# A change to a kernel

A Trainium2 kernel in Tile. Each change is traced through the code before it is run; then its result is given, and at the end why.

## The inputs

From the reference program:

~~~python
D_MODEL = 1024
BATCH = 1
SEQ = 256
DEPTH = 2
N_A_LAYERS = DEPTH // 2
N_B_LAYERS = DEPTH - N_A_LAYERS
N_DENSE = (DEPTH + 1) // 2
N_MOE = DEPTH // 2
CONV_K = 31
N_HEADS = 16
HEAD_DIM = D_MODEL // N_HEADS
MOBA_BLOCK = 256
MOBA_TOPK = 3
Q_CHUNK = 32
D_FF = ((8 * D_MODEL // 3 + 255) // 256) * 256
N_EXPERTS = 8
TOP_K_EXPERTS = 2
D_FF_EXPERT = 7 * D_MODEL // 2
ALPHA = (2.0 * DEPTH) ** 0.25
BETA = (8.0 * DEPTH) ** -0.25
LN_EPS = 1e-5
NEG_INF = -1e30
ADA_INIT = 0.5
kernel_name = "yoco_conformer_moba_deepnorm_moe"
_drawn_inputs = setup_inputs
def setup_inputs(seed: int = 0) -> dict:
    key = jax.random.key(seed)
    ks = jax.random.split(key, 32)
    D = D_MODEL
    def nrm(k, shape, std):
        return jax.random.normal(k, shape, dtype=jnp.float32) * std
    return {
        "x": nrm(ks[0], (BATCH, SEQ, D), 1.0),
        "c": nrm(ks[1], (BATCH, D), 1.0),
        "ada_w": nrm(ks[2], (DEPTH, D, 6 * D), ADA_INIT * D ** -0.5),
        "ada_b": nrm(ks[3], (DEPTH, 6 * D), 0.01),
        "ln_g": 1.0 + nrm(ks[4], (DEPTH, 2, D), 0.05),
        "ln_b": nrm(ks[5], (DEPTH, 2, D), 0.01),
        "conv_in_w": nrm(ks[6], (N_A_LAYERS, D, 2 * D), D ** -0.5),
        "conv_in_b": nrm(ks[7], (N_A_LAYERS, 2 * D), 0.01),
        "conv_dw_w": nrm(ks[8], (N_A_LAYERS, CONV_K, D), CONV_K ** -0.5),
        "conv_dw_b": nrm(ks[9], (N_A_LAYERS, D), 0.01),
        "conv_norm_g": 1.0 + nrm(ks[10], (N_A_LAYERS, D), 0.05),
        "conv_norm_b": nrm(ks[11], (N_A_LAYERS, D), 0.01),
        "conv_out_w": nrm(ks[12], (N_A_LAYERS, D, D), BETA * D ** -0.5),
        "conv_out_b": nrm(ks[13], (N_A_LAYERS, D), 0.01),
        "kv_ada_w": nrm(ks[14], (D, 2 * D), ADA_INIT * D ** -0.5),
        "kv_ada_b": nrm(ks[15], (2 * D,), 0.01),
        "w_kv": nrm(ks[16], (D, 2 * D), D ** -0.5),
        "w_q": nrm(ks[17], (N_B_LAYERS, D, D), D ** -0.5),
        "w_o": nrm(ks[18], (N_B_LAYERS, D, D), BETA * D ** -0.5),
        "ffn_w13": nrm(ks[19], (N_DENSE, D, 2 * D_FF), D ** -0.5),
        "ffn_w2": nrm(ks[20], (N_DENSE, D_FF, D), BETA * D_FF ** -0.5),
        "router_w": nrm(ks[21], (N_MOE, D, N_EXPERTS), D ** -0.5),
        "router_b": nrm(ks[22], (N_MOE, N_EXPERTS), 0.01),
        "moe_w13": nrm(ks[23], (N_MOE, N_EXPERTS, D, 2 * D_FF_EXPERT), D ** -0.5),
        "moe_w2": nrm(ks[24], (N_MOE, N_EXPERTS, D_FF_EXPERT, D), BETA * D_FF_EXPERT ** -0.5),
    }
def setup_inputs(seed=0):
    import zlib
    import numpy as np
    out = dict(_drawn_inputs(seed))
    spreads = {}
    factors = {'ada_b': 3.382,
     'conv_in_b': 5.185,
     'conv_dw_b': 4.795,
     'conv_norm_g': 2.732,
     'conv_norm_b': 20.804,
     'conv_out_b': 3.24,
     'kv_ada_b': 5.922,
     'router_b': 3.058}
    for name, (base, spread) in spreads.items():
        noise = np.random.default_rng([zlib.crc32(name.encode()), seed]).standard_normal(out[name].shape)
        drawn = base * np.exp(spread * noise) if base else spread * noise
        out[name] = jnp.asarray(drawn.astype(out[name].dtype))
    for name, factor in factors.items():
        out[name] = (out[name] * factor).astype(out[name].dtype)
    return out
~~~

## The kernel

This version passes the check below. Parts that the changes do not touch are left out, as marked.

~~~python
import math
from contextlib import ExitStack
import numpy as np
import concourse.bass as bass
import concourse.tile as tile
from concourse import mybir
from concourse.masks import make_identity
from concourse._compat import with_exitstack
F32 = mybir.dt.float32
F32R = mybir.dt.float32r
I32 = mybir.dt.int32
U32 = mybir.dt.uint32
AF = mybir.ActivationFunctionType
ALU = mybir.AluOpType
AX = mybir.AxisListType
P = 128
D = 1024
KB = D // P
S = 256
NT = S // P
CK = 31
H = 16
DH = 64
FF = 2816
NE = 8
FE = 3584
CAP = 128
ALPHA = (2.0 * 2) ** 0.25
EPS = 1e-5
SLOPES = [2.0 ** (-8.0 * (h + 1) / H) for h in range(H)]
MASKED = 2.56e32
_INS = ["x", "c", "ada_w", "ada_b", "ln_g", "ln_b", "conv_in_w", "conv_in_b", "conv_dw_w", "conv_dw_b",
        "conv_norm_g", "conv_norm_b", "conv_out_w", "conv_out_b", "kv_ada_w", "kv_ada_b", "w_kv", "w_q",
        "w_o", "ffn_w13", "ffn_w2", "router_w", "router_b", "moe_w13", "moe_w2"]
_STREAMED = ("ada_w", "kv_ada_w", "conv_in_w", "conv_out_w", "ffn_w13", "ffn_w2", "w_kv", "w_q", "w_o", "moe_w13",
             "moe_w2")
TILES = 453
class Weight:
    def __init__(self, stream, order, name, *idx, c0=0):
        self.stream, self.order, self.name, self.idx, self.c0 = stream, order, name, idx, c0
    def part(self, c0):
        return Weight(self.stream, self.order, self.name, *self.idx, c0=self.c0 + c0)
    def tile(self, r0, n, c0, width):
        t = self.order.setdefault((self.name, self.idx, r0, n, self.c0 + c0, width), len(self.order))
        return self.stream[t].rearrange("p (k n) -> p k n", k=n)
def packed(inputs, order):
    assert len(order) == TILES
    out = np.empty((TILES, P, 2048), np.float32)
    for (name, idx, r0, n, c0, width), t in order.items():
        w = inputs[name]
        for i in idx:
            w = w[i]
        out[t] = w[r0:r0 + n * P, c0:c0 + width].reshape(n, P, width).transpose(1, 0, 2).reshape(P, 2048)
    return out
CONV_VECTOR = (((0, 0, CK), (2, 0, CK)), ((4, 0, CK), (5, 11, CK), (7, 27, CK)))
FIRST = 2
SPLIT_POOL = ("ci2_0", "ci4_0", )
LN_ADD = ((1, 1),)
CONV_POOL = ((1, 0, CK), (3, 0, CK), (5, 0, 11))
CONV_TENSOR = ((6, 0, CK), (7, 0, 27))
@with_exitstack
def build(ctx: ExitStack, tc: tile.TileContext, a: dict, dbg: dict | None = None):
    nc = tc.nc
    cpool = ctx.enter_context(tc.tile_pool(name="cpool", bufs=1))
    wraw = ctx.enter_context(tc.tile_pool(name="wraw", bufs=6))
    wsp = ctx.enter_context(tc.tile_pool(name="wsp", bufs=3))
    act = ctx.enter_context(tc.tile_pool(name="act", bufs=1))
    tmp = ctx.enter_context(tc.tile_pool(name="tmp", bufs=2))
    small = ctx.enter_context(tc.tile_pool(name="small", bufs=2))
    psum = ctx.enter_context(tc.tile_pool(name="psum", bufs=4, space=bass.MemoryType.PSUM))
    def dump(name, ap):
        if dbg is not None and name in dbg:
            nc.sync.dma_start(dbg[name], ap)
    def after(*ins):
        stack = ExitStack()
        for i in ins:
            stack.enter_context(tc.issue_after(i.ins))
        return stack
    def mmps(name):
        return psum.tile([P, 512], F32, tag="mm", name=name, bufs=3)
    def accps(name):
        return psum.tile([P, 512], F32, tag="acc", name=name)
    def sideps(name):
        return psum.tile([P, 512], F32, tag="side", name=name, bufs=1)
    crows = small.tile([KB, P], F32, tag="crows", name="crows", bufs=1)
    nc.sync.dma_start(crows[:], a["c"][0].rearrange("(k p) -> k p", p=P))
    dwrows = tmp.tile([124, 2, P], F32, tag="g32", name="dwrows")
    nc.scalar.dma_start(dwrows[:], a["conv_dw_w"][0].rearrange("j (k p) -> (j k) p", p=P)
                        .rearrange("(u r) p -> r u p", u=2))
    ident = cpool.tile([P, P], F32, name="ident")
    make_identity(nc, ident)
    onesr = cpool.tile([P, P], F32R, name="ones")
    nc.vector.tensor_scalar(onesr[:], ident[:], 0.0, 1.0, op0=ALU.mult, op1=ALU.add)
    ones = onesr[:].bitcast(F32)
    eps = cpool.tile([P, 1], F32, name="eps")
    nc.gpsimd.memset(eps[:], EPS)
    ps = mmps("ps_c")
    nc.tensor.transpose(ps[:, :KB], crows[:], ident[:KB, :KB])
    cact = cpool.tile([P, KB], F32, name="cact")
    nc.scalar.activation(cact[:], ps[:, :KB], AF.Sigmoid)
    nc.vector.tensor_tensor(cact[:], cact[:], ps[:, :KB], op=ALU.mult)
    crep = cpool.tile([P, KB, 32], F32, name="crep")
    nc.vector.tensor_copy(crep[:], cact[:, :, None].to_broadcast([P, KB, 32]))
    rows = tmp.tile([104, P], F32, tag="h32", name="rows")
    off = 0
    for nm, n in (("conv_in_b", 16), ("conv_dw_b", 8), ("conv_norm_g", 8), ("conv_norm_b", 8), ("ln_g", 32),
                  ("ln_b", 32)):
        ap = a[nm]
        dims = " ".join(f"d{i}" for i in range(len(ap.shape)))
        nc.scalar.dma_start(rows[off:off + n, :], ap.rearrange(f"{dims} -> ({dims})").rearrange("(k p) -> k p", p=P))
        off += n
    dwT = cpool.tile([P, CK * KB], F32, name="dwT")
    ps = mmps("ps_dw")
# ... lines 114 to 116 left out
    C_IN_B, C_DW_B, C_NG, C_NB, C_LNG, C_LNB = 0, 16, 24, 32, 40, 72
    xtm = act.tile([P, NT, D], F32, tag="xtm", name="xtm")
    def columns():
        cols = cpool.tile([P, 104], F32, name="cols")
        ps = mmps("ps_cols")
        nc.tensor.transpose(ps[:, :104], rows[:], ident[:104, :104])
        nc.vector.tensor_copy(cols[:], ps[:, :104])
        return cols
    spare = {"cout1": ("ab", 2), "cout2": ("ab", 2), "cout3": ("big0", 1), "e2_0_256": ("cd", 4), "eu0_1024_0": ("cd", 4), "eu0_1024_1": ("xtm", 1)}
    def load(src, shape, name, parts=1):
        if name in spare:
            tag, bufs = spare.pop(name)
            t = act.tile([P] + list(shape), F32, tag=tag, name=name, bufs=bufs)
        else:
            t = wraw.tile([P] + list(shape), F32, tag="raw", name=name)
        n = shape[0] // parts
        for i in range(parts):
            last_load[:] = [nc.sync.dma_start(t[:, i * n:(i + 1) * n], src[:, i * n:(i + 1) * n])]
        return t
    last_load = []
    last_split, last_mm, last_norm, last_gt = [], [], [], []
    def split(raw, shape, name, spare=False, parts=1, gates=(), sub=None):
        if spare:
            hi, lo = [act.tile([P] + list(shape), F32R, tag="cd", name=f"{name}_{u}", bufs=4) for u in "hl"]
        else:
            hi = wsp.tile([P] + list(shape), F32R, tag="whi", name=name + "_h")
            lo = wsp.tile([P] + list(shape), F32R, tag="wlo", name=name + "_l")
        n = shape[0] // parts
        for i in range(parts):
            ks = slice(i * n, (i + 1) * n)
            with after(*(gates[i] if gates else ())):
                ia = nc.scalar.activation(hi[:, ks], raw[:, ks], AF.Copy)
                iv = (sub or nc.vector).tensor_tensor(lo[:, ks], raw[:, ks], hi[:, ks].bitcast(F32), op=ALU.subtract)
        last_split[:] = [ia, iv]
        return hi, lo
    def wtile(src, shape, name, spare=False, parts=1, gates=()):
        return split(load(src, shape, name, 1 if gates else parts), shape, name, spare, parts, gates,
                     nc.gpsimd if name in SPLIT_POOL else None)
    def mm3(out, l, r, start, stop):
        (lh, ll), (rh, rl) = l, r
        nc.tensor.matmul(out, lh, rh, start=start, stop=False)
        nc.tensor.matmul(out, ll, rh, start=False, stop=False)
        return nc.tensor.matmul(out, lh, rl, start=False, stop=stop)
    class Ada:
        def __init__(self, w, b, name):
            self.w, self.b, self.name, self.k, self.raw, self.sum = w, b, name, [0, 0], {}, {}
            self.ps = sideps(name + "_ps")
        def fetch(self, h, n=KB // 2):
            for q in range(self.k[h], min(KB // 2, self.k[h] + n)):
                if (h, q) not in self.raw:
                    self.raw[h, q] = load(self.w.tile(q * 2 * P, 2, h * D, D), [2, D], f"{self.name}_w{h}{q}",
                                              2 if (self.name, q) == ("e00", 3) else 1)
        def step(self, h, n=KB // 2):
            self.fetch(h, n)
            for q in range(self.k[h], min(KB // 2, self.k[h] + n)):
                raw = self.raw.pop((h, q))
                for j in range(2):
                    for g in range(4):
                        nc.tensor.matmul(self.ps[32 * g:32 * g + 32, h * 256:(h + 1) * 256], crep[:, 2 * q + j, :],
                                         raw[:, j, g * 256:(g + 1) * 256], start=(q == 0 and j == 0),
                                         stop=(q == KB // 2 - 1 and j == 1))
            self.k[h] = min(KB // 2, self.k[h] + n)
        def vstep(self, h, n=KB // 2):
            self.fetch(h, n)
            for q in range(self.k[h], min(KB // 2, self.k[h] + n)):
                raw = self.raw.pop((h, q))
                for j in range(2):
                    w, c = raw[:, j, :], cact[:, 2 * q + j:2 * q + j + 1]
                    if h not in self.sum:
                        self.sum[h] = tmp.tile([P, D], F32, tag="gm", name=f"{self.name}_s{h}"), q
# ... lines 187 to 191 left out
        def done(self, h):
            self.step(h)
            if h in self.sum:
                s, q = self.sum.pop(h)
                for g in range(4):
                    nc.tensor.matmul(self.ps[32 * g:32 * g + 32, h * 256:(h + 1) * 256], ones[:, :32],
                                     s[:, g * 256:(g + 1) * 256], start=(q == 0), stop=True)
            bias = tmp.tile([P, 256], F32, tag="adab", name=f"{self.name}_b{h}", bufs=2)
            nc.sync.dma_start(bias[:], self.b[h * D:(h + 1) * D].rearrange("(g n) -> g n", g=4)[:, None, :]
                              .to_broadcast([4, 32, 256]))
            e = small.tile([P, 256], F32, tag="adae", name=f"{self.name}_e{h}", bufs=2)
            nc.vector.tensor_tensor(e[:], self.ps[:, h * 256:(h + 1) * 256], bias[:], op=ALU.add)
            return e
    def ada_cols(e, name, bank=mmps):
        c = small.tile([P, KB], F32, tag="adac", name=name + "_c", bufs=9)
        ps = bank(name + "_tr")
        for m in range(2):
            nc.tensor.transpose(ps[:, m * P:(m + 1) * P], e[:, m * P:(m + 1) * P], ident[:])
        nc.vector.tensor_copy(c[:].rearrange("p (g m) -> p g m", g=4),
                              ps[:, :2 * P].rearrange("p (m g r) -> p g m r", m=2, g=4)[:, :, :, 0])
        return c
    def row_parts(e, name, bank=mmps, part=True):
        if part:
            hi, lo = [tmp.tile([P, 256], F32R, tag="adab", name=f"{name}_{u}", bufs=2) for u in "hl"]
            nc.vector.tensor_copy(hi[:], e[:])
            nc.vector.tensor_tensor(lo[:], e[:], hi[:].bitcast(F32), op=ALU.subtract)
        for g in range(4):
            ps = bank(f"{name}_ps{g}")
            gs = slice(32 * g, 32 * g + 1)
            if part:
                nc.tensor.matmul(ps[:, :256], onesr[gs, :], hi[gs, :], start=True, stop=False)
                nc.tensor.matmul(ps[:, :256], onesr[gs, :], lo[gs, :], start=False, stop=True)
            else:
                nc.tensor.matmul(ps[:, :256], ones[gs, :], e[gs, :], start=True, stop=True)
            yield slice(g * 256, (g + 1) * 256), ps[:, :256]
    def gate_row(e, name, bank=mmps, part=True):
        r = act.tile([P, D], F32, tag="grow", name=name, bufs=1)
        for sl, ps in row_parts(e, name, bank, part):
            nc.scalar.activation(r[:, sl], ps, AF.Copy, bias=1.0)
        return r
    def row_bcast(src, name, tag="row", bufs=2):
        r = act.tile([P, D], F32, tag=tag, name=name, bufs=bufs)
        nc.sync.dma_start(r[:], src[None, :].to_broadcast([P, D]))
        return r
    def affine(sc, sh, ln, name):
        A = small.tile([P, KB], F32, tag="affA", name=name + "_A", bufs=4)
        B = small.tile([P, KB], F32, tag="affB", name=name + "_B", bufs=4)
# ... lines 239 to 248 left out
    def pair8(name, tag, shape=(KB, S)):
        n = {"ab": 2, "cd": 4}[tag]
        return [act.tile([P] + list(shape), F32R, tag=tag, name=f"{name}_{u}", bufs=n) for u in "hl"]
    def to_dmajor(src, name):
        pss = [accps(f"{name}_tr{q}") for q in range(KB // 2)]
        for t in range(NT):
            for q in range(KB // 2):
                for j in range(2):
                    k = 2 * q + j
                    tr = nc.tensor.transpose(pss[q][:, j * S + t * P:j * S + (t + 1) * P],
                                             src[:, t, k * P:(k + 1) * P], ident[:])
        last_mm[:] = [tr]
        return pss
    def modulate(pss, aff, name, tag):
        (A, B), (hh, hl) = aff, tag if isinstance(tag, tuple) else pair8(name, tag)
        for q, ps in enumerate(pss):
            h32 = tmp.tile([P, 2, S], F32, tag="h32", name=f"{name}_f{q}")
# ... lines 266 to 274 left out
    def rstd_of(var, name, n=1, out=None):
        w = small.tile([P, 3, n], F32, tag=f"lnw{n}", name=name + "_w")
        v, t, r = w[:, 0], w[:, 1], w[:, 2]
        nc.scalar.activation(t, var, AF.Sqrt, bias=eps[:, 0:1])
# ... lines 279 to 288 left out
    def post_ln(acc, G, XB, name, hook=None):
        xhat = act.tile([P, NT, D], F32, tag="big0", name=name)
        for t in range(NT):
            st = small.tile([P, 2, 6], F32, tag="bnst", name=f"{name}_st{t}")
# ... lines 293 to 300 left out
            mv = small.tile([P, 2], F32, tag="bnmv", name=f"{name}_mv{t}")
# ... lines 302 to 306 left out
            nmr = small.tile([P, 1], F32, tag="bnnm", name=f"{name}_nm{t}")
# ... lines 308 to 314 left out
    def ln_rows(ln):
        l, i = divmod(ln, 2)
        return row_bcast(a["ln_g"][l, i], f"lng{ln}"), row_bcast(a["ln_b"][l, i], f"lnb{ln}")
    def next_xb(xhat, rows, name):
        xb = act.tile([P, NT, D], F32, tag="xtm", name=name)
# ... lines 320 to 329 left out
        return xb
    def rows_tm(acc, tiles, nrows):
        for t in range(NT):
            ts = slice(t * P, (t + 1) * P)
            for n in range(2):
                cs = slice(n * 512, (n + 1) * 512)
                for r0, (gh, gl, b0), (wh, wl) in tiles:
                    for j in range(2):
                        last_mm[:] = [mm3(acc[t][n][:], (gh[:, b0 + j, ts], gl[:, b0 + j, ts]), (wh[:, j, cs], wl[:, j, cs]),
                            r0 + j * P == 0, r0 + j * P == nrows - P)]
    def row_tile(w, r0, name, spare=False):
        return wtile(w.tile(r0, 2, 0, D), [2, D], f"{name}{r0}", spare)
    def proj_tm(hT, w, name, behind=()):
        acc = [[accps(f"{name}_a{t}{n}") for n in range(2)] for t in range(NT)]
        tiles = [(q * 2 * P, (hT[0], hT[1], 2 * q), w[q] if isinstance(w, list) else row_tile(w, q * 2 * P, name))
                 for q in range(KB // 2)]
        for i, part in enumerate((tiles[:1], tiles[1:2], tiles[2:])):
            with after(*behind[i:i + 1]):
                rows_tm(acc, part, D)
        return acc
    def coltile(w, c0, width, q, name, parts=1, gates=()):
        if f"{name}_{q}" in early:
            return early.pop(f"{name}_{q}")
        n = 2048 // width
        return wtile(w.tile(q * n * P, n, c0, width), [n, width],
                     f"{name}_{q}", parts=parts, gates=gates)
    early = {}
    def colchunk(w, c0, width, name, lead=(), parts=1):
        return list(lead) + [coltile(w, c0, width, q, name, parts) for q in range(len(lead), KB * width // 2048)]
    def dmajor(ps, tiles, hT):
        k0 = 0
        for wh, wl in tiles:
            n = wh.shape[1]
            for f in range(2 * len(ps)):
                out = ps[f // 2][:, f % 2 * S:(f % 2 + 1) * S]
                fs = slice(f * P, (f + 1) * P)
                for k in range(n):
                    low = hT[1][(k0 + k) // 4][:, (k0 + k) % 4, :] if isinstance(hT[1], list) else hT[1][:, k0 + k, :]
                    mm3(out, (wh[:, k, fs], wl[:, k, fs]), (hT[0][:, k0 + k, :], low),
                        k0 + k == 0 and f % 2 == 0, k0 + k == KB - 1 and f % 2 == 1)
            k0 += n
    ab = a["ada_b"]
    def weight(name, *idx, c0=0):
        return Weight(a["stream"], a["order"], name, *idx, c0=c0)
    def ada_group(l, g, name):
        return Ada(weight("ada_w", l, c0=g * 2048), ab[l, g * 2048:(g + 1) * 2048], name)
    dgs = {}
    def tap_w(i, j):
        return dwT[:, j * KB + i:j * KB + i + 1]
    def conv_diag(i, u):
        dgs[i, u] = act.tile([P, 16, P], F32, tag="cd", name=f"dg{i}_{u}", bufs=4)
        for j in range(16 * u, min(dict((b, e) for b, _, e in CONV_TENSOR)[i], 16 * u + 16)):
            nc.scalar.activation(dgs[i, u][:, j % 16, :], ident[:], AF.Copy, scale=tap_w(i, j))
    win = weight("conv_in_w", 0)
    def in_cols(t):
        return (D if t % 2 == 0 else 0) + t // 2 * 256
    conv_diag(CONV_TENSOR[0][0], 0)
    conv_diag(CONV_TENSOR[0][0], 1)
    e00 = ada_group(0, 0, "e00")
    e00.step(1, 3)
    nc.sync.dma_start(xtm[:], a["x"][0].rearrange("(t p) d -> p t d", p=P))
    e00.step(1)
    cols = columns()
    xps = to_dmajor(xtm, "x")
    c00c = ada_cols(e00.done(1), "c00c")
    A = small.tile([P, KB], F32, tag="affA", name="aff0_A", bufs=4)
    nc.vector.tensor_scalar(A[:], c00c[:], 1.0, None, op0=ALU.add)
    hs = (act.tile([P, KB, S], F32R, tag="big0", name="hs0_h"),
          [tmp.tile([P, KB // 2, S], F32R, tag="gm", name=f"hs0_l{u}") for u in range(2)])
    _, (la, _) = modulate(xps, (A, None), "hs0", hs)
    with after(la):
        conv_diag(CONV_TENSOR[1][0], 0)
    wfirst = []
    for t in range(FIRST):
        if t:
            e00.fetch(0, 3)
        wfirst += colchunk(win, in_cols(t), 256, f"ci{t}", parts=1 if t else 2)
    c00h = ada_cols(e00.done(0), "c00h", sideps)
    hT, behind = modulate(xps, (A, c00h), "h0", "ab")
    shp = small.tile([P, KB, 2], F32R, tag="shp", name="shp", bufs=1)
    nc.vector.tensor_copy(shp[:, :, 0], c00h[:])
    ishp = nc.vector.tensor_tensor(shp[:, :, 1], c00h[:], shp[:, :, 0].bitcast(F32), op=ALU.subtract)
    psfirst = []
    for t in range(FIRST):
        psfirst.append(mmps(f"cip{t}"))
        dmajor([psfirst[-1]], wfirst[t:t + 1], hs)
    psr = sideps("shw")
    for t, (wh, wl) in enumerate(wfirst):
        for k in range(KB):
            for u, w in enumerate((wh, wl)):
                nc.tensor.matmul(psr[0:2, t * 256:(t + 1) * 256], shp[:, k, :], w[:, k, :], start=(t == k == u == 0),
                                 stop=(t == FIRST - 1 and k == KB - 1 and u == 1))
    shr = tmp.tile([P, FIRST * 256], F32, tag="g32", name="shr")
# ... lines 423 to 426 left out
    cin = small.tile([P, FIRST, 2], F32, tag="cin", name="cin", bufs=1)
    for t in range(FIRST):
        b0 = C_IN_B + in_cols(t) // P
        nc.vector.tensor_tensor(cin[:, t, :], psc[:, 2 * t:2 * t + 2], cols[:, b0:b0 + 2], op=ALU.add)
    U = act.tile([P, KB, S + CK - 1], F32, tag="big0", name="U")
    nc.gpsimd.memset(U[:, :, 0:CK - 1], 0.0)
    def conv_vector(grp):
        dst, ps = {}, [accps(f"cvv{i}") for i, _, _ in grp]
        for u, (i, j0, j1) in enumerate(grp):
            dst[i] = dw[:, i, :] if j0 == 0 else tmp.tile([P, S], F32, tag="g32", name=f"cp{i}")[:]
        for j in range(CK):
            for u, (i, j0, j1) in enumerate(grp):
                part = ps[u][:, :S]
                if j == j0:
                    nc.vector.tensor_scalar(part, U[:, i, j:j + S], tap_w(i, j),
                                            cols[:, C_DW_B + i:C_DW_B + i + 1] if j == 0 else None, op0=ALU.mult,
                                            **({"op1": ALU.add} if j == 0 else {}))
                elif j0 < j < j1:
                    nc.vector.scalar_tensor_tensor(part if j < j1 - 1 else dst[i], U[:, i, j:j + S], tap_w(i, j), part,
                                                   op0=ALU.mult, op1=ALU.add)
        return dst
    conv_last, conv_evac = [], []
    def conv_pool(i, j0, j1):
        nc.scalar.activation(dw[:, i, :], U[:, i, j0:j0 + S], AF.Identity, scale=tap_w(i, j0),
                             bias=cols[:, C_DW_B + i:C_DW_B + i + 1])
        for b0 in range(j0 + 1, j1, 4):
            pr = tmp.tile([P, 4, S], F32, tag="gm", name=f"pr{i}_{b0}")
            for j in range(b0, min(j1, b0 + 4)):
                ia = nc.scalar.activation(pr[:, j - b0, :], U[:, i, j:j + S], AF.Copy, scale=tap_w(i, j))
                iv = nc.gpsimd.tensor_tensor(dw[:, i, :], dw[:, i, :], pr[:, j - b0, :], op=ALU.add)
                conv_last[:] = [ia, iv]
    def conv_tensor(i, j0, j1):
        ps = mmps(f"cv{i}")
        for j in range(j0, j1):
            nc.tensor.matmul(ps[:, :S], dgs[i, j // 16][:, j % 16, :], U[:, i, j:j + S], start=(j == j0),
                             stop=(j == j1 - 1))
        conv_evac[:] = [nc.scalar.activation(dw[:, i, :], ps[:, :S], AF.Identity, bias=cols[:, C_DW_B + i:C_DW_B + i + 1])]
    def in_tile(t):
        b0 = C_IN_B + in_cols(t) // P
        if t < FIRST:
            return psfirst[t], [cin[:, t, f:f + 1] for f in range(2)]
        with after(*(behind if t > FIRST else [ishp])):
            w = colchunk(win, in_cols(t), 256, f"ci{t}", parts=1)
        ps = mmps(f"cip{t}")
        dmajor([ps], w, hT)
        return ps, [cols[:, b0 + f:b0 + f + 1] for f in range(2)]
    for ch in range(4):
        ps, bias = in_tile(2 * ch)
        sg = tmp.tile([P, 2, S], F32, tag="h32", name=f"sg{ch}")
        for j in range(2):
            nc.scalar.activation(sg[:, j, :], ps[:, j * S:(j + 1) * S], AF.Sigmoid, bias=bias[j])
        ps, bias = in_tile(2 * ch + 1)
        for j in range(2):
            nc.vector.scalar_tensor_tensor(U[:, ch * 2 + j, CK - 1:], ps[:, j * S:(j + 1) * S], bias[j], sg[:, j, :],
                                           op0=ALU.add, op1=ALU.mult)
        if ch == 0:
            dw = act.tile([P, KB, S], F32, tag="cd", name="dw", bufs=4)
    for i, j0, j1 in CONV_POOL:
        conv_pool(i, j0, j1)
    parts = {}
    for grp in CONV_VECTOR:
        parts.update(conv_vector(grp))
    with after(*last_load):
        bout = row_bcast(a["conv_out_b"][0], "bout")
        lnr = ln_rows(0)
    e01 = ada_group(0, 1, "e01")
    e01.step(0)
    e01.step(1, 2)
    conv_tensor(*CONV_TENSOR[0])
    conv_diag(CONV_TENSOR[1][0], 1)
    conv_tensor(*CONV_TENSOR[1])
    e01_0 = e01.done(0)
    for i, j0, j1 in (p for grp in CONV_VECTOR for p in grp):
        if j0:
            conv_last.append(nc.vector.tensor_tensor(dw[:, i, :], dw[:, i, :], parts[i], op=ALU.add))
    dump("U", U[:, :, CK - 1:])
    dump("dw", dw[:])
    wout = []
    for q in range(KB // 2):
        raw = load(weight("conv_out_w", 0).tile(q * 2 * P, 2, 0, D), [2, D], f"cout{q}")
        with after(*conv_last, *(conv_evac if q else ())):
            wout.append(split(raw, [2, D], f"cout{q}", q == 3, sub=nc.gpsimd))
    bst = small.tile([P, NT, KB // 2, 6], F32, tag="cnst", name="cn_st", bufs=1)
    trs = []
    for i, k0 in enumerate((0, 2, 4, 6)):
        ps = mmps(f"cn_tr{k0}")
        for t in range(NT):
            for j in range(2):
                tr = nc.tensor.transpose(ps[:, t * S + j * P:t * S + (j + 1) * P], dw[:, k0 + j, t * P:(t + 1) * P], ident[:])
        for t in range(NT):
            nc.vector.bn_stats(bst[:, t, i, :], ps[:, t * S:(t + 1) * S])
        trs.append(tr)
    mv = small.tile([P, NT, 2], F32, tag="cnmv", name="cn_mv", bufs=1)
    for t in range(NT):
        nc.vector.bn_aggr(mv[:, t, :], bst[:, t])
    rn = small.tile([P, 2, NT], F32, tag="cnrn", name="cn_rn", bufs=1)
    rc = rstd_of(mv[:, :, 1], "cn", n=NT)
    dgm = tmp.tile([P, 2 * NT, P], F32, tag="g32", name="cn_dg")
    for t in range(NT):
        nc.vector.tensor_scalar(dgm[:, t, :], ident[:], rc[:, t:t + 1], None, op0=ALU.mult)
    nc.vector.scalar_tensor_tensor(rn[:, 0, :], mv[:, :, 0], -1.0, rc, op0=ALU.mult, op1=ALU.mult)
    for t in range(NT):
        nc.vector.tensor_scalar(dgm[:, NT + t, :], ident[:], rn[:, 0, t:t + 1], None, op0=ALU.mult)
    e02 = ada_group(0, 2, "e02")
    with after(*trs):
        e01.step(1)
        e01_1 = e01.done(1)
        e02.step(0, 2)
    e02.fetch(0)
    psr = accps("cn_rows")
    for u in range(2):
        rows = nc.tensor.matmul(psr[:, u * S:(u + 1) * S], ones[:],
                                dgm[:, u * NT:(u + 1) * NT, :].rearrange("p t c -> p (t c)"), start=True, stop=True)
    with after(rows):
        e02.step(0)
        G01 = gate_row(e01_0, "G01", part=False)
        c01h = ada_cols(e01_1, "c01h")
        e02.fetch(1)
    zh, zl = pair8("z", "ab")
    for q in range(KB // 2):
        ks = slice(2 * q, 2 * q + 2)
        for u, op in enumerate((ALU.mult, ALU.add)):
            nc.vector.tensor_tensor(dw[:, ks, :], dw[:, ks, :],
                                    psr[:, None, u * S:(u + 1) * S].to_broadcast([P, 2, S]), op=op)
        z32 = tmp.tile([P, 2, S], F32, tag="h32", name=f"z{q}")
        for j in range(2):
            k = 2 * q + j
            nc.scalar.activation(z32[:, j, :], dw[:, k, :], AF.Silu, scale=cols[:, C_NG + k:C_NG + k + 1],
                                 bias=cols[:, C_NB + k:C_NB + k + 1])
        nc.scalar.activation(zh[:, ks, :], z32[:], AF.Copy)
        lz = nc.vector.tensor_tensor(zl[:, ks, :], z32[:], zh[:, ks, :].bitcast(F32), op=ALU.subtract)
    with after(lz):
        nc.vector.tensor_tensor(bout[:], bout[:], G01[:], op=ALU.mult)
        for t in range(NT):
            nc.vector.scalar_tensor_tensor(xtm[:, t, :], xtm[:, t, :], ALPHA, bout[:], op0=ALU.mult, op1=ALU.add)
    acc = proj_tm((zh, zl), wout, "cout")
    w13, w2 = weight("ffn_w13", 0), weight("ffn_w2", 0)
    lead = [coltile(w13, 0, 512, 0, "fa0")]
    with after(lz):
        c02c = ada_cols(e02.done(0), "c02c")
    with after(*last_mm):
        e02.step(1)
        G02e = e02.done(1)
    ekv = Ada(weight("kv_ada_w"), a["kv_ada_b"], "ekv")
    ekv.fetch(0, 3)
    xh0 = post_ln(acc, G01, xtm, "xh0")
    dump("xh0", xh0[:])
    pss = to_dmajor(xh0, "x1")
    with after(*last_mm):
        ekv.step(0, 3)
    hT, last = modulate(pss, affine(c02c[:], c01h[:], 0, "aff1"), "h1", "ab")
    acc = [[accps(f"ff_a{t}{n}") for n in range(2)] for t in range(NT)]
    def ffn_up(c0, width, lead=()):
        nb = width // P
        gt = act.tile([P, 2, nb, S], F32R, tag="cd", name=f"gt{c0}", bufs=4)
# ... lines 582 to 586 left out
        for q, ps in enumerate(pss):
            ss.append(tmp.tile([P, 512], F32, tag="h32", name=f"s{c0}_{q}"))
# ... lines 589 to 592 left out
        for q, ps in enumerate(pss):
            g = tmp.tile([P, 512], F32, tag="g32", name=f"g{c0}_{q}")
            nc.vector.tensor_tensor(g[:], ss[q][:], ps[:], op=ALU.mult)
            ghq = gh[:, 2 * q:2 * q + 2, :].rearrange("p k s -> p (k s)")
            nc.scalar.activation(ghq, g[:], AF.Copy)
            nc.vector.tensor_tensor(gl[:, 2 * q:2 * q + 2, :].rearrange("p k s -> p (k s)"), g[:],
                                    ghq.bitcast(F32), op=ALU.subtract)
        return [(c0 + 2 * q * P, (gh, gl, 2 * q)) for q in range(nb // 2)]
    def ffn_down(parts):
        rows_tm(acc, [(r0, b0, row_tile(w2, r0, "f2_")) for r0, b0 in parts], FF)
    pend = []
    for i, c0 in enumerate(range(0, FF, 512)):
        if i == 0:
            with after(last[1]):
# ... lines 607 to 609 left out
        if i == 1:
            with after(*last_mm):
                G02 = gate_row(G02e, "G02")
            with after(last_split[1]):
                xb = next_xb(xh0, lnr, "xb1")
        if i == 1:
            ekv.vstep(0)
        if i == 2:
            ekv.vstep(1)
            ckvh, ckvc = [ada_cols(ekv.done(h), f"ckv{h}") for h in range(2)]
            e10 = ada_group(1, 0, "e10")
            lnr = ln_rows(1)
        if i in (3, 4):
            e10.vstep(i - 3)
        if i == 4:
            c10h, c10c = [ada_cols(e10.done(h), f"c10{h}") for h in range(2)]
            e11 = ada_group(1, 1, "e11")
        while len(pend) > 1:
            ffn_down([pend.pop(0)])
# ... lines 629 to 631 left out
    ffn_down(pend)
    wkv, wq, wo = weight("w_kv"), weight("w_q", 0), weight("w_o", 0)
    lead = [coltile(wq, 0, 512, 0, "qk0q")]
    e11.fetch(0)
    e11.fetch(1)
    with after(*last_mm):
        e11.step(0)
    xh1 = post_ln(acc, G02, xb, "xh1")
    dump("xh1", xh1[:])
    aq, akv = affine(c10c[:], c10h[:], 1, "affq"), affine(ckvc[:], ckvh[:], 1, "affkv")
    pss = to_dmajor(xh1, "x2")
    with after(*last_mm):
        e11.step(1)
    hq, last = modulate(pss, aq, "hq", "cd")
    with after(*last):
        lead.append(coltile(wq, 0, 512, 1, "qk0q"))
    hkv, last = modulate(pss, akv, "hkv", "ab")
    qT = act.tile([P, KB, S], F32, tag="big0", name="qT")
    kT = act.tile([P, KB, S], F32, tag="cd", name="kT", bufs=4)
    V = act.tile([P, NT, D], F32, tag="cd", name="V", bufs=4)
# ... lines 652 to 667 left out
    SP = [(0, P), (P, P + S)]
    dist = act.tile([P, P + S + 16], F32, tag="dist", name="dist")
# ... lines 670 to 675 left out
    def scores(hb, bank):
        sc = act.tile([P, 2, P + S], F32, tag="cd", name=f"sc{hb}", bufs=4)
        mx = small.tile([P, NT, 2], F32, tag="mx", name=f"mx{hb}")
        sm = small.tile([P, NT, 2], F32, tag="sm", name=f"sm{hb}")
# ... lines 680 to 698 left out
    acc = proj_tm(hkv, wkv.part(D), "vproj")
# ... lines 700 to 707 left out
    for hb in range(KB):
        sc = scs.pop(hb)
        pso = mmps(f"pso{hb}")
        PT = tmp.tile([P, 2, S + P], F32, tag="gm", name=f"PT{hb}")
# ... lines 712 to 727 left out
    acc = proj_tm((oh, ol), wo, "wo", [pvs[0], pvs[0], pvs[-1]])
    lead = [coltile(weight("moe_w13", 0, 0), 0, 512, 0, "eu0_0")]
    A, B = affine(c12c[:], c11h[:], 2, "aff3")
    rwb = act.tile([P, 3 * KB + 1, NE], F32, tag="dist", name="rw")
# ... lines 732 to 735 left out
    rs = small.tile([P, 2, NE], F32, tag="rs", name="rs", bufs=1)
# ... lines 737 to 739 left out
    ps = mmps("rws")
# ... lines 741 to 743 left out
    ioe = small.tile([P, CAP], F32, tag="ioe", name="ioe", bufs=1)
    nc.gpsimd.iota(ioe[:], pattern=[[1, CAP]], base=0, channel_multiplier=0, allow_small_or_imprecise_dtypes=True)
    tri = cpool.tile([P, P], F32, name="tri")
# ... lines 747 to 749 left out
    def pre_logits(t, y):
        for u in range(2):
# ... lines 752 to 755 left out
            yT = tmp.tile([P, 4, P], F32, tag="g32" if t else "h32", name=f"yT{t}{u}")
# ... lines 757 to 776 left out
    lg = small.tile([P, NT, NE], F32, tag="lg", name="lg", bufs=1)
# ... lines 778 to 781 left out
    top = small.tile([P, NT, 8], F32, tag="top", name="top", bufs=1)
    tix = small.tile([P, NT, 8], U32, tag="tix", name="tix", bufs=1)
# ... lines 784 to 786 left out
    tif = small.tile([P, NT, 2], F32, tag="tif", name="tif", bufs=1)
    nc.vector.tensor_copy(tif[:], tix[:, :, 0:2])
    pick = small.tile([P, NT, 2, NE], F32, tag="pick", name="pick", bufs=1)
    nc.vector.tensor_tensor(pick[:], ioe[:, None, None, :NE].to_broadcast([P, NT, 2, NE]),
                            tif[:, :, :, None].to_broadcast([P, NT, 2, NE]), op=ALU.is_equal)
    M = small.tile([P, NT, NE], F32, tag="M", name="M", bufs=1)
# ... lines 793 to 800 left out
    m1 = small.tile([P, NT, NE], F32, tag="m1", name="m1", bufs=1)
    nc.vector.tensor_scalar(m1[:], M[:], -4096.0, 4096.0, op0=ALU.mult, op1=ALU.add)
    pos = small.tile([P, NT, NE], F32, tag="pos", name="pos", bufs=1)
    last_pos = nc.vector.tensor_tensor(pos[:], m1[:], psp[:, 0:2 * NE].rearrange("p (t e) -> p t e", t=NT), op=ALU.add)
    pos2 = small.tile([P, NT, NE], F32, tag="pos2", name="pos2", bufs=1)
    gates = small.tile([P, NT, NE], F32, tag="gates", name="gates", bufs=1)
    cmi = small.tile([P, 1], I32, tag="cmi", name="cmi", bufs=1)
    w01 = small.tile([P, 2, NT], F32, tag="w01", name="w01", bufs=1)
    nc.vector.tensor_tensor(w01[:, 1, :], top[:, :, 1], top[:, :, 0], op=ALU.subtract)
    nc.scalar.activation(w01[:, 1, :], w01[:, 1, :], AF.Exp)
    def route_rest():
# ... lines 812 to 822 left out
        cmax = small.tile([P, 1], F32, tag="cmax", name="cmax", bufs=1)
        nc.vector.tensor_reduce(cmax[:], psn[:, 0:NE], axis=AX.X, op=ALU.max)
        nc.vector.tensor_copy(cmi[:], cmax[:])
    class Gather:
        def __init__(self, e0, n, posx, name):
            self.n, self.name = n, name
            self.oneh = tmp.tile([P, NT, n, CAP], F32R, tag="oneh", name=name + "_P", bufs=1)
            for t in range(NT):
                for i in range(n):
                    self.last = nc.vector.tensor_scalar(self.oneh[:, t, i, :], ioe[:], posx[:, t, e0 + i:e0 + i + 1],
                                                        None, op0=ALU.is_equal)
            self.xe = [act.tile([P, 2, KB, CAP], F32R, tag="cd", name=f"{name}_x{i}", bufs=4) for i in range(n)]
            self.pt = [act.tile([P, S], F32R, tag="pt", name=f"{name}_pt{i}", bufs=4) for i in range(n)]
        def block(self, k, bank=mmps):
# ... lines 837 to 843 left out
            x32 = tmp.tile([P, n, CAP], F32, tag="h32", name=f"{self.name}_f{k}")
# ... lines 845 to 851 left out
        def transposes(self):
            for i in range(self.n):
                ps = sideps(f"{self.name}_pt{i}")
                for t in range(NT):
                    nc.tensor.transpose(ps[:, t * P:(t + 1) * P], self.oneh[:, t, i, :].bitcast(F32), ident[:])
                nc.scalar.activation(self.pt[i][:], ps[:, :S], AF.Copy)
        def result(self):
            return [(x[:, 0], x[:, 1], p) for x, p in zip(self.xe, self.pt)]
    def exp_up(e, j, xe, lead=()):
        w = weight("moe_w13", 0, e)
        ps = []
# ... lines 863 to 871 left out
        s = tmp.tile([P, 512], F32, tag="h32", name=f"es{e}_{j}")
        g = tmp.tile([P, 512], F32, tag="g32", name=f"eg{e}_{j}")
# ... lines 874 to 878 left out
        gt = tmp.tile([P, 2, 4, CAP], F32R, tag="gm", name=f"egt{e}_{j}")
# ... lines 880 to 882 left out
        iv = nc.vector.tensor_tensor(gl.rearrange("p m c -> p (m c)"), pt[:], ghf.bitcast(F32), op=ALU.subtract)
# ... lines 884 to 886 left out
    def exp_down(e, j, gh, gl):
# ... lines 888 to 891 left out
        if e == NE - 1 and j == FE // 512 - 1:
            for n in range(2):
                src = w.tile(j * 512, 4, n * 512, 512)
                parts = [(0, 2), (2, 4)]
                name = f"e2_{e}_last{n}"
                raw = wraw.tile([P, 4, 512], F32, tag="raw", name=name)
                hi = wsp.tile([P, 4, 512], F32R, tag="whi", name=name + "_h")
                lo = wsp.tile([P, 4, 512], F32R, tag="wlo", name=name + "_l")
# ... lines 900 to 910 left out
        for q in range(2):
            r0 = j * 512 + q * 256
            wh, wl = wtile(w.tile(r0, 2, 0, D), [2, D], f"e2_{e}_{r0}",
# ... lines 914 to 920 left out
    def weigh(e):
        o = oacc.pop(e)
        om = act.tile([P, 2, 2, 512], F32R, tag="big0", name=f"om{e}")
        for n in range(2):
            ns = slice(n * 512, (n + 1) * 512)
            og = tmp.tile([P, 512], F32, tag="g32", name=f"og{e}_{n}")
            nc.vector.tensor_tensor(og[:], o[n][:], G12[:, ns], op=ALU.mult)
            nc.scalar.activation(om[:, n, 0, :], og[:], AF.Copy)
            nc.vector.tensor_tensor(om[:, n, 1, :], og[:], om[:, n, 0, :].bitcast(F32), op=ALU.subtract)
        return om
    def combine(e, om, pt, n):
        ns = slice(n * 512, (n + 1) * 512)
        for t in range(NT):
            ps = mmps(f"cb{e}_{n}{t}")
            nc.tensor.matmul(ps[:], pt[:, t * P:(t + 1) * P], om[:, n, 0, :], start=True, stop=False)
            nc.tensor.matmul(ps[:], pt[:, t * P:(t + 1) * P], om[:, n, 1, :], start=False, stop=True)
            onto(e, ps, t, ns)
    def onto(e, ps, t, ns):
        nc.vector.scalar_tensor_tensor(xb[:, t, ns], ps[:], gates[:, t, e:e + 1], xb[:, t, ns], op0=ALU.mult,
                                       op1=ALU.add)
    def finish(e, pt):
        o = oacc.pop(e)
        for n in range(2):
            ns = slice(n * 512, (n + 1) * 512)
            og = tmp.tile([P, 512], F32, tag="g32", name=f"og{e}_{n}")
            nc.vector.tensor_tensor(og[:], o[n][:], G12[:, ns], op=ALU.mult)
            for t in range(NT):
                ps = mmps(f"cb{e}_{n}{t}")
                nc.tensor.matmul(ps[:], pt[:, t * P:(t + 1) * P].bitcast(F32), og[:], start=True, stop=True)
                onto(e, ps, t, ns)
    class Last:
        def __init__(self, gat):
            e = NE - 1
            hot = tmp.tile([P, NT, CAP], F32, tag="h32", name="hotg")
# ... lines 955 to 959 left out
            self.pt = act.tile([P, S], F32, tag="pt", name="ptg", bufs=4)
# ... lines 961 to 964 left out
        def close(self):
            o = oacc.pop(NE - 1)
            for n in range(2):
                ns = slice(n * 512, (n + 1) * 512)
                og = tmp.tile([P, 512], F32, tag="g32", name=f"ogl_{n}")
                nc.vector.tensor_tensor(og[:], o[n][:], G12[:, ns], op=ALU.mult)
                for t in range(NT):
                    ps = mmps(f"cbl{t}") if n else self.ps[t]
                    nc.tensor.matmul(ps[:], self.pt[:, t * P:(t + 1) * P], og[:], start=n == 1, stop=True)
                    if n:
                        nc.vector.tensor_tensor(xb[:, t, ns], ps[:], xb[:, t, ns], op=ALU.add)
            return [[self.ps[t][:], xb[:, t, 512:]] for t in range(NT)]
# ... lines 977 to 1030 left out
    def fin_rows():
        for u, e in enumerate(fine):
            r = act.tile([P, D], F32, tag="row", name=f"fin{u}", bufs=2)
            for sl, ps in row_parts(e, f"fin{u}"):
                nc.scalar.activation(r[:, sl], ps, AF.Copy)
            fin.append(r)
    fine = []
    def fin_load():
        for nm in ("ln_g", "ln_b"):
            fine.append(small.tile([P, 256], F32, tag="adae", name=f"fin_{nm}", bufs=2))
            nc.sync.dma_start(fine[-1][:], a[nm][1, 1].rearrange("(g n) -> g n", g=4)[:, None, :]
                              .to_broadcast([4, 32, 256]))
    G12 = None
    def gate2():
        nonlocal G12
        G12 = gate_row(e12_1, "G12")
    def resid():
        nonlocal xb
        xb = next_xb(xh2, lnr, "xb3")
    res = experts(pos, "g", lead, {(0, 1): route_rest, (0, 4): gate2, (0, 5): resid, (0, 6): fin_load}, fin_rows)
    g, b = fin
    mvf = small.tile([P, NT, 2], F32, tag="mvf", name="mvf", bufs=1)
    rf = small.tile([P, NT], F32, tag="rf", name="rf", bufs=1)
    xo = act.tile([P, NT, D], F32, tag="big0", name="xo")
    def final_norm(name, x):
        for t in range(NT):
            st = small.tile([P, 2, 6], F32, tag="bnst", name=f"{name}_st{t}")
            for n in range(2):
                nc.vector.bn_stats(st[:, n, :], x[t][n])
            nc.vector.bn_aggr(mvf[:, t, :], st[:])
        rstd_of(mvf[:, :, 1], name, NT, rf[:])
        for t in range(NT):
            for n in range(2):
                ns = slice(n * 512, (n + 1) * 512)
                nc.vector.scalar_tensor_tensor(xo[:, t, ns], x[t][n], mvf[:, t, 0:1], g[:, ns], op0=ALU.subtract,
                                               op1=ALU.mult)
# ... lines 1067 to 1079 left out
def kernel(**inputs):
# ... lines 1081 to 1087 left out
    for name in _INS:
# ... lines 1089 to 1092 left out
        args[name] = nc.dram_tensor(f"in_{name}_dram", v.shape, _mybir.dt.from_np(v.dtype), kind="ExternalInput").ap()
    args["stream"] = nc.dram_tensor("in_stream_dram", (TILES, P, 2048), F32, kind="ExternalInput").ap()
    args["order"] = {}
    args["out"] = nc.dram_tensor("out_0_dram", (1, S, D), F32, kind="ExternalOutput").ap()
# ... lines 1097 to 1102 left out
~~~

## The check

Each version is built for the chip and then run in the instruction-level simulator with its race detector on. The run must end, and the outputs must be finite and agree with the reference within bounds. A version can fail by a data race, a semaphore race, a deadlock, NaN or inf, wrong values, a read of memory that it has not written, or a refusal by the build. The simulator fills memory that was never written with NaN and refuses most reads of bytes that still belong to an earlier tile. Tile gives a tile its slot at its first write; tiles of one tag take their slots in the order in which the code first writes them, while other ready work may be reordered; a deadlock over slots is found when the kernel is built.

## Change 1, to the kernel above

~~~diff
--- before.py
+++ after.py
@@ -52,12 +52,12 @@
             w = w[i]
         out[t] = w[r0:r0 + n * P, c0:c0 + width].reshape(n, P, width).transpose(1, 0, 2).reshape(P, 2048)
     return out
-CONV_VECTOR = (((0, 0, CK), (2, 0, CK)), ((4, 0, CK), (5, 11, CK), (7, 27, CK)))
+CONV_VECTOR = (((0, 0, CK), (2, 0, CK), (3, 22, CK)), ((5, 0, CK), (7, 16, CK)))
 FIRST = 2
 SPLIT_POOL = ("ci2_0", "ci4_0", )
 LN_ADD = ((1, 1),)
-CONV_POOL = ((1, 0, CK), (3, 0, CK), (5, 0, 11))
-CONV_TENSOR = ((6, 0, CK), (7, 0, 27))
+CONV_POOL = ((1, 0, CK), (3, 0, 22))
+CONV_TENSOR = ((4, 0, CK), (6, 0, CK), (7, 0, 16))
 @with_exitstack
 def build(ctx: ExitStack, tc: tile.TileContext, a: dict, dbg: dict | None = None):
     nc = tc.nc
@@ -135,7 +135,7 @@
         return t
     last_load = []
     last_split, last_mm, last_norm, last_gt = [], [], [], []
-    def split(raw, shape, name, spare=False, parts=1, gates=(), sub=None):
+    def split(raw, shape, name, spare=False, parts=1, gates=(), sub=None, cut=1, behind=()):
         if spare:
             hi, lo = [act.tile([P] + list(shape), F32R, tag="cd", name=f"{name}_{u}", bufs=4) for u in "hl"]
         else:
@@ -146,7 +146,12 @@
             ks = slice(i * n, (i + 1) * n)
             with after(*(gates[i] if gates else ())):
                 ia = nc.scalar.activation(hi[:, ks], raw[:, ks], AF.Copy)
-                iv = (sub or nc.vector).tensor_tensor(lo[:, ks], raw[:, ks], hi[:, ks].bitcast(F32), op=ALU.subtract)
+                with after(*behind):
+                    for u in range(cut):
+                        w = shape[-1] // cut
+                        us = slice(u * w, (u + 1) * w)
+                        iv = (sub or nc.vector).tensor_tensor(lo[:, ks, us], raw[:, ks, us],
+                                                              hi[:, ks, us].bitcast(F32), op=ALU.subtract)
         last_split[:] = [ia, iv]
         return hi, lo
     def wtile(src, shape, name, spare=False, parts=1, gates=()):
@@ -445,7 +450,7 @@
                     nc.vector.scalar_tensor_tensor(part if j < j1 - 1 else dst[i], U[:, i, j:j + S], tap_w(i, j), part,
                                                    op0=ALU.mult, op1=ALU.add)
         return dst
-    conv_last, conv_evac = [], []
+    conv_last = []
     def conv_pool(i, j0, j1):
         nc.scalar.activation(dw[:, i, :], U[:, i, j0:j0 + S], AF.Identity, scale=tap_w(i, j0),
                              bias=cols[:, C_DW_B + i:C_DW_B + i + 1])
@@ -460,7 +465,11 @@
         for j in range(j0, j1):
             nc.tensor.matmul(ps[:, :S], dgs[i, j // 16][:, j % 16, :], U[:, i, j:j + S], start=(j == j0),
                              stop=(j == j1 - 1))
-        conv_evac[:] = [nc.scalar.activation(dw[:, i, :], ps[:, :S], AF.Identity, bias=cols[:, C_DW_B + i:C_DW_B + i + 1])]
+        bias = cols[:, C_DW_B + i:C_DW_B + i + 1]
+        if i in parts:
+            nc.vector.scalar_tensor_tensor(dw[:, i, :], ps[:, :S], bias, parts[i], op0=ALU.add, op1=ALU.add)
+        else:
+            nc.scalar.activation(dw[:, i, :], ps[:, :S], AF.Identity, bias=bias)
     def in_tile(t):
         b0 = C_IN_B + in_cols(t) // P
         if t < FIRST:
@@ -481,34 +490,33 @@
                                            op0=ALU.add, op1=ALU.mult)
         if ch == 0:
             dw = act.tile([P, KB, S], F32, tag="cd", name="dw", bufs=4)
+    e01, e02 = ada_group(0, 1, "e01"), ada_group(0, 2, "e02")
+    wo0 = weight("conv_out_w", 0)
+    def load_out(q):
+        return load(wo0.tile(q * 2 * P, 2, 0, D), [2, D], f"cout{q}")
+    e01.fetch(0)
+    rout = [load_out(0)]
+    e01.fetch(1, 1)
+    rout += [load_out(1), load_out(2)]
     for i, j0, j1 in CONV_POOL:
         conv_pool(i, j0, j1)
     parts = {}
-    for grp in CONV_VECTOR:
-        parts.update(conv_vector(grp))
+    parts.update(conv_vector(CONV_VECTOR[0]))
+    for i, j0, j1 in CONV_VECTOR[0]:
+        if j0:
+            conv_last.append(nc.gpsimd.tensor_tensor(dw[:, i, :], dw[:, i, :], parts[i], op=ALU.add))
+    wout = []
+    for q in range(2):
+        with after(*conv_last):
+            wout.append(split(rout[q], [2, D], f"cout{q}", sub=nc.gpsimd, cut=2))
+    parts.update(conv_vector(CONV_VECTOR[1]))
     with after(*last_load):
         bout = row_bcast(a["conv_out_b"][0], "bout")
         lnr = ln_rows(0)
-    e01 = ada_group(0, 1, "e01")
-    e01.step(0)
-    e01.step(1, 2)
-    conv_tensor(*CONV_TENSOR[0])
-    conv_diag(CONV_TENSOR[1][0], 1)
-    conv_tensor(*CONV_TENSOR[1])
-    e01_0 = e01.done(0)
-    for i, j0, j1 in (p for grp in CONV_VECTOR for p in grp):
-        if j0:
-            conv_last.append(nc.vector.tensor_tensor(dw[:, i, :], dw[:, i, :], parts[i], op=ALU.add))
-    dump("U", U[:, :, CK - 1:])
-    dump("dw", dw[:])
-    wout = []
-    for q in range(KB // 2):
-        raw = load(weight("conv_out_w", 0).tile(q * 2 * P, 2, 0, D), [2, D], f"cout{q}")
-        with after(*conv_last, *(conv_evac if q else ())):
-            wout.append(split(raw, [2, D], f"cout{q}", q == 3, sub=nc.gpsimd))
     bst = small.tile([P, NT, KB // 2, 6], F32, tag="cnst", name="cn_st", bufs=1)
     trs = []
-    for i, k0 in enumerate((0, 2, 4, 6)):
+    def cn_stats(i):
+        k0 = 2 * i
         ps = mmps(f"cn_tr{k0}")
         for t in range(NT):
             for j in range(2):
@@ -516,6 +524,16 @@
         for t in range(NT):
             nc.vector.bn_stats(bst[:, t, i, :], ps[:, t * S:(t + 1) * S])
         trs.append(tr)
+    conv_tensor(*CONV_TENSOR[0])
+    conv_diag(CONV_TENSOR[1][0], 1)
+    conv_tensor(*CONV_TENSOR[1])
+    conv_diag(CONV_TENSOR[2][0], 0)
+    conv_tensor(*CONV_TENSOR[2])
+    dump("U", U[:, :, CK - 1:])
+    dump("dw", dw[:])
+    for i in range(KB // 2):
+        cn_stats(i)
+    rout.append(load_out(3))
     mv = small.tile([P, NT, 2], F32, tag="cnmv", name="cn_mv", bufs=1)
     for t in range(NT):
         nc.vector.bn_aggr(mv[:, t, :], bst[:, t])
@@ -527,21 +545,19 @@
     nc.vector.scalar_tensor_tensor(rn[:, 0, :], mv[:, :, 0], -1.0, rc, op0=ALU.mult, op1=ALU.mult)
     for t in range(NT):
         nc.vector.tensor_scalar(dgm[:, NT + t, :], ident[:], rn[:, 0, t:t + 1], None, op0=ALU.mult)
-    e02 = ada_group(0, 2, "e02")
     with after(*trs):
-        e01.step(1)
-        e01_1 = e01.done(1)
-        e02.step(0, 2)
+        e01.step(0)
+        e01_0 = e01.done(0)
+        e01.step(1, 1)
+    e01.fetch(1)
     e02.fetch(0)
     psr = accps("cn_rows")
     for u in range(2):
         rows = nc.tensor.matmul(psr[:, u * S:(u + 1) * S], ones[:],
                                 dgm[:, u * NT:(u + 1) * NT, :].rearrange("p t c -> p (t c)"), start=True, stop=True)
     with after(rows):
-        e02.step(0)
-        G01 = gate_row(e01_0, "G01", part=False)
-        c01h = ada_cols(e01_1, "c01h")
-        e02.fetch(1)
+        e01.step(1)
+        e01_1 = e01.done(1)
     zh, zl = pair8("z", "ab")
     for q in range(KB // 2):
         ks = slice(2 * q, 2 * q + 2)
@@ -553,16 +569,22 @@
             k = 2 * q + j
             nc.scalar.activation(z32[:, j, :], dw[:, k, :], AF.Silu, scale=cols[:, C_NG + k:C_NG + k + 1],
                                  bias=cols[:, C_NB + k:C_NB + k + 1])
-        nc.scalar.activation(zh[:, ks, :], z32[:], AF.Copy)
+        iz = nc.scalar.activation(zh[:, ks, :], z32[:], AF.Copy)
         lz = nc.vector.tensor_tensor(zl[:, ks, :], z32[:], zh[:, ks, :].bitcast(F32), op=ALU.subtract)
-    with after(lz):
+    for q in (2, 3):
+        wout.append(split(rout[q], [2, D], f"cout{q}", q == 3, behind=[lz]))
+    with after(iz, rows):
+        G01 = gate_row(e01_0, "G01", part=False)
+    acc = proj_tm((zh, zl), wout, "cout")
+    with after(*last_split):
         nc.vector.tensor_tensor(bout[:], bout[:], G01[:], op=ALU.mult)
         for t in range(NT):
             nc.vector.scalar_tensor_tensor(xtm[:, t, :], xtm[:, t, :], ALPHA, bout[:], op0=ALU.mult, op1=ALU.add)
-    acc = proj_tm((zh, zl), wout, "cout")
+        c01h = ada_cols(e01_1, "c01h")
     w13, w2 = weight("ffn_w13", 0), weight("ffn_w2", 0)
     lead = [coltile(w13, 0, 512, 0, "fa0")]
-    with after(lz):
+    with after(*last_split):
+        e02.step(0)
         c02c = ada_cols(e02.done(0), "c02c")
     with after(*last_mm):
         e02.step(1)
~~~

### Trace

1. The diff in order, without judgement.
 - `CONV_VECTOR`, `CONV_POOL` and `CONV_TENSOR` share the 8 channel blocks of `dw` out differently. Block 4 moves to TensorE, block 5 wholly to the vector list, block 3 becomes pool plus vector, and block 7 becomes tensor plus vector.
 - `split` gains `cut` and `behind`, and its subtraction is cut along the last axis. Tags `whi`, `wlo`, `cd`.
 - `conv_evac` goes. `conv_tensor` folds in `parts[i]` with a vector instruction when there is one.
 - `e01` and `e02` (tag `side`, 1 slot) are created early. `load_out(0..2)` moves ahead of the convolution (tags `raw` and `ab`).
 - The splits of `cout0` and `cout1` move between the two vector groups. Three `conv_tensor` calls follow, then `cn_stats`, then `load_out(3)` (tag `big0`).
 - `e01.step`, `done`, `G01` and `c01h` move. The splits of `cout2` and `cout3` move behind the `z` loop, with `behind=[lz]`.

2. Coverage of `dw`. Vector: 0, 2 and 5 whole; 3 has taps 22..30; 7 has taps 16..30. Pool: 1 whole; 3 has taps 0..21. Tensor: 4 and 6 whole; 7 has taps 0..15. Every block gets 31 taps. The depthwise bias enters block 3 in `conv_pool`, block 7 in `conv_tensor`, and vector blocks only at `j == 0`, so once each.

3. Is `parts` bound when `conv_tensor` reads it? `parts = {}` and both `update` calls precede the first `conv_tensor`. Keys are 0, 2, 3, 5 and 7. Tensor blocks 4 and 6 are absent and take the activation branch; block 7 takes `nc.vector.scalar_tensor_tensor(dw[:, i, :], ps[:, :S], bias, parts[i], ...)`. That has one PSUM tensor, one SBUF tensor and a `[P, 1]` scalar, within the Trainium skill's PSUM rule of at most one tensor input from PSUM for VectorE. The GpSimd add for block 3 reads `cp3` in `tmp`, which is SBUF, so GpSimd touches no PSUM.

4. Tag `cd`, 4 slots. First writes: `dg4_0`, `dg4_1`, `dg6_0`, `dw`. Then `dg6_1` takes the slot of `dg4_0` once `conv_tensor(4)` has run, and `dg7_0` takes one after it. For block 7 the range is `range(0, min(16, 16))`, 16 diagonals, and `j // 16` is 0 for every tap read. `cout3_h` and `cout3_l` come after the diagonals. No cycle here.

5. Tag `raw`, 6 slots. `e01.fetch(0)` takes 4, `cout0` 1 and `e01.fetch(1, 1)` 1: six. `cout0` is read by its split, which waits on `conv_last` only. After `e01.step(0)` and `step(1, 1)` five slots open, besides that of `cout0`. Three loads of `e01.fetch(1)` and four of `e02.fetch(0)` make seven for six slots; the last load waits for `e01.step(1)`, which waits on `rows` and on raw tiles already loaded. It closes.

6. Tag `side`, 1 slot. `e01.ps` is first written in `e01.step(0)` and last read in `e01.done(1)`; `e02.ps` is first written in `e02.step(0)`, traced later. The early objects hold no slot until then.

7. Tag `acc`, 4 slots. Group 0 of the vector list takes 3, group 1 takes 2, so one waits for a group 0 accumulator. Those readers sit earlier on the vector engine. It closes.

8. Tag `ab`, 2 slots (`n = {"ab": 2, "cd": 4}[tag]`). Who uses it now? `spare = {"cout1": ("ab", 2), "cout2": ("ab", 2), "cout3": ("big0", 1), ...}` is unchanged, and `load_out(q)` passes the names `cout1` and `cout2`. In order of first write: `h0_h`, `h0_l` (read by the last `in_tile`), then raw `cout1`, raw `cout2`, then `zh`, `zl` from `pair8("z", "ab")`.
 - Raw `cout1` is read by the split for `q` in `range(2)`, traced before the `z` loop. Its slot becomes free, and `zh` can take it.
 - Raw `cout2` is read only by `wout.append(split(rout[q], [2, D], f"cout{q}", q == 3, behind=[lz]))`, in `for q in (2, 3)`, traced after the `z` loop.
 - `zl` therefore needs the slot of raw `cout2`: both others of the tag are accounted for, one being `zh`, which is live until `proj_tm`.

9. Could the scheduler hoist the `cout2` split ahead of `zl`? The half `hi` on ScalarE has no edge to `lz` and may go early. The half `lo` stands in `with after(*behind):`, and `sub` is not given, so it is a `nc.vector.tensor_tensor`. `lz` is also a `nc.vector.tensor_tensor`, so `issue_after` ties `lo` behind it on the same engine. `lz` is the name as left by the last trip, q = 3, which writes `zl[:, 6:8, :]`.
 - Trip q = 0 of the loop first writes `zl[:, 0:2, :]` and asks for the slot. The slot is held by raw `cout2` until `lo` has read it.
 - `lo` waits for the `lz` of q = 3, which needs `zl` to have its slot at q = 0.
 - That is a closed cycle: `zl` slot → release of raw `cout2` → `lo` of `cout2` → `lz` → `zl` slot.

10. Does any other slot break it? `bufs` is 2 at every printed use of the tag. `spare.pop(name)` in `load` gives `cout2` that tag with no other condition. In the old code all four splits preceded the `z` loop, and their `after` edges were on the convolution only, so raw `cout2` could be released first. The new edge behind `lz` is what takes this away.

11. The remaining places, briefly. `cout3` in `big0` follows `U`, whose last reader is `conv_tensor`; `cout3` itself is read after `lz` but competes with no `z` tile. `cut=2` halves 1024 columns into two 512-column subtractions covering everything. Lines left out of `vstep` and `modulate` do not bear on step 9.

12. Weighing. Steps 2 to 7 and 11 found nothing. Step 9 gives a cycle that holds on every schedule, since it is made of one slot wait and one explicit edge on the vector engine. A slot deadlock is found while the kernel is built, ahead of any run. The forecast is that the build stops on a deadlock over the `ab` slots.

Verdict before the run: it deadlocks (chance of passing: 3 in 100).

### Result

The version deadlocked.

~~~text
DeadlockException: Deadlock detected!
Tile rw_4805 (needed by I-4806, InstDMACopy from kernel.py::755) is waiting for a slot of tag 'dist' of pool 'act' (bufs=1); all of that tag's slots are held by dist_4180.
Tile lnb0_1118 (needed by I-1119, InstDMACopy from kernel.py::239) is waiting for a slot of tag 'row' of pool 'act' (bufs=2); all of that tag's slots are held by bout_1114, lng0_1116.
Tile G01_ps3_1422 (needed by I-1423, InstMatmult from kernel.py::230) is waiting for a slot of tag 'mm' of pool 'psum' (bufs=3); all of that tag's slots are held by G01_ps0_1413, G01_ps1_1416, G01_ps2_1419.
Tile z_l_1375 (needed by I-1382, InstTensorTensor from kernel.py::573) is waiting for a slot of tag 'ab' of pool 'act' (bufs=2); all of that tag's slots are held by cout2_859, z_h_1374.
Tile z2_1392 (needed by I-1393, InstActivation from kernel.py::570) is waiting for a slot of tag 'h32' of pool 'tmp' (bufs=2); all of that tag's slots are held by z0_1378, z1_1385.
Tile ekv_w01_1627 (needed by I-1628, InstDMACopy from kernel.py::134) is waiting for a slot of tag 'raw' of pool 'wraw' (bufs=6); all of that tag's slots are held by e02_w10_1580, e02_w11_1582, e02_w12_1584, e02_w13_1586, ekv_w00_1625, fa0_0_1533.
Tile fa0_0_h_1535 (needed by I-1537, InstActivation from kernel.py::148) is waiting for a slot of tag 'whi' of pool 'wsp' (bufs=3); all of that tag's slots are held by cout0_h_1055, cout1_h_1060, cout2_h_1404.
If the tiles on a line above must be live at the same time, raise bufs= for their tag or give some of them another tag.
  line 1119, in kernel: with _tile.TileContext(nc, schedule_with_timeline_sim=True) as tc:
~~~

## Trying a fix

Step 9 found this cycle: the message has z_l_1375 waiting for tag 'ab' (bufs=2), held by cout2_859 and z_h_1374. A repair must keep raw cout2 off 'ab'; dropping its spare entry does so and keeps the `lz` ordering.

~~~diff
--- before.py
+++ after.py
@@ -123,5 +123,5 @@
         nc.vector.tensor_copy(cols[:], ps[:, :104])
         return cols
-    spare = {"cout1": ("ab", 2), "cout2": ("ab", 2), "cout3": ("big0", 1), "e2_0_256": ("cd", 4), "eu0_1024_0": ("cd", 4), "eu0_1024_1": ("xtm", 1)}
+    spare = {"cout1": ("ab", 2), "cout3": ("big0", 1), "e2_0_256": ("cd", 4), "eu0_1024_0": ("cd", 4), "eu0_1024_1": ("xtm", 1)}
     def load(src, shape, name, parts=1):
         if name in spare:
~~~

`zl` now needs only the slot of cout1, whose split precedes the `z` loop. Raw cout2 becomes the seventh tile on six 'raw' slots and waits for cout0's split. It then holds one slot until `lz`; the other five take three e01 and two e02 loads, and `e01.step(1)` frees three. `lz` needs none of the later loads. No space is added. A second fault hidden behind the deadlock remains the main risk. Chance of passing: 87 in 100.

The patched version passed the check.

The pass confirms that moving `cout2` off `ab` ends the cycle and that the `raw` slots close; the version was not run on a chip. This is a cure. "A repair must keep raw cout2 off 'ab'" is too strong: splitting `cout2` ahead of the `z` loop would also break the wait. Given up is `cout2`'s load ahead of a freed `raw` slot; `bout`, behind `last_load`, now waits with it.

## Why change 1 failed

A waiting tile gets a slot only once every reader of a tile holding one is done; this follows from the Tile slot behaviour and the message. While the other slots of the tag stay held, a reader ordered behind the waiting tile's own last write can therefore never free the slot. Before the change, all four splits stood ahead of the `z` loop with edges on the convolution only, so `cout2` could be released first.

On a chip. The build stops while the instructions are being ordered, so no program exists and nothing reaches a chip.

The trace in hindsight. The forecast was right, and steps 8 and 9 decided it. One slip is in step 8: "both others of the tag are accounted for". The tag has two slots, so besides `cout2`'s there is one, held by `zh`; the conclusion stands. Another is in step 1: block 7 does not become tensor plus vector, since it already was, with `(7, 0, 27)` and `(7, 27, CK)`; only its cut moves from tap 27 to tap 16, and nothing later rests on it. Step 9's remark that `hi` "may go early" agrees with `cout2_h` already holding a `whi` slot in the message. The pass of the patched version, which keeps the moved splits and `behind=[lz]`, shows that both were safe once `cout2` left `ab`.

To carry over. When a reader of a tile is moved behind other work or given an ordering edge to it, list which tag the tile's slot comes from, and check that no tile which that work must write first needs this slot while the other slots of the tag stay held.
